# A change to a kernel

A Trainium2 kernel in Tile for eight cores. Each change is traced through the code before it is run; then its result is given, and at the end why.

## The inputs

From the reference program:

~~~python
D_MODEL = 1024
BATCH = 1
SEQ = 512
DEPTH = 2
CHUNK = 128
A_HEADS = 4
A_HEAD_DIM = D_MODEL // 8
A_WIDTH = A_HEADS * A_HEAD_DIM
POOL_WINDOWS = (2, 4, 8, 16)
POOL_GROUPS = len(POOL_WINDOWS)
POOL_DIM = D_MODEL // 8
B_WIDTH = POOL_GROUPS * POOL_DIM
MIX_WIDTH = A_WIDTH + B_WIDTH
IN_WIDTH = 2 * A_WIDTH + B_WIDTH
CONV_DIM = D_MODEL
CONV_WIDTH = 31
FFN_DIM = ((8 * D_MODEL // 3 + 127) // 128) * 128
FFN_CONV_WIDTH = 3
DEEPNORM_ALPHA = (2 * DEPTH) ** 0.25
DEEPNORM_BETA = (8 * DEPTH) ** -0.25
ADA_INIT = 0.5
LN_EPS = 1e-5
N_EVEN = (DEPTH + 1) // 2
N_ODD = DEPTH // 2
kernel_name = "hybrid_sgu_pool_conformer_deepnorm_adaln"
_first_inputs = setup_float32
_narrow_inputs = setup_float32
~~~

The reference program's inputs, by name, type and shape, before any split over the cores:

~~~text
x: bfloat16 [1, 512, 1024]
c: bfloat16 [1, 1024]
mix_ada_w: bfloat16 [2, 1024, 3072]
mix_ada_b: bfloat16 [2, 3072]
mix_ln_g: bfloat16 [2, 1024]
mix_ln_b: bfloat16 [2, 1024]
ab_w_in: bfloat16 [1, 1024, 1536]
ab_sgu_ln_g: bfloat16 [1, 512]
ab_sgu_ln_b: bfloat16 [1, 512]
ab_ws: bfloat16 [1, 4, 128, 128]
ab_bs: bfloat16 [1, 4, 128]
ab_pool_w: bfloat16 [1, 4, 128, 128]
ab_pool_scale: bfloat16 [1, 512]
ab_w_out: bfloat16 [1, 1024, 1024]
cv_w_in: bfloat16 [1, 1024, 2048]
cv_dw: bfloat16 [1, 31, 1024]
cv_dw_b: bfloat16 [1, 1024]
cv_ln_g: bfloat16 [1, 1024]
cv_ln_b: bfloat16 [1, 1024]
cv_w_out: bfloat16 [1, 1024, 1024]
ffn_ada_w: bfloat16 [2, 1024, 3072]
ffn_ada_b: bfloat16 [2, 3072]
ffn_w_up: bfloat16 [2, 1024, 5632]
ffn_dw: bfloat16 [2, 3, 5632]
ffn_dw_b: bfloat16 [2, 5632]
ffn_w_down: bfloat16 [2, 2816, 1024]
ffn_ln_g: bfloat16 [2, 1024]
ffn_ln_b: bfloat16 [2, 1024]
~~~

## The kernel

This version passes the check below.

~~~python
import contextlib
from concourse import mybir
import concourse.bass as bass
from concourse.replica_groups import PhysicalAddress, get_dma_mask_from_physical, logical_to_physical_core_id
BF = mybir.dt.bfloat16
F32 = mybir.dt.float32
AF = mybir.ActivationFunctionType
ALU = mybir.AluOpType
D = 1024
SEQ = 512
NC = 8
TOK = SEQ // NC
KT = D // 128
FH = 352
ALPHA = 4.0 ** 0.25
EPS = 1e-5
FW = [128, 128, 96]
WINDOWS = (2, 4, 8, 16)
TAPS = 31
ALL = ("core_a", "core_b", "hbm")
def input_shard_spec():
    return {
        "mix_ada_w": (None, None, ALL),
        "ffn_ada_w": (None, None, ALL),
        "mix_ada_b": (None, ALL),
        "ffn_ada_b": (None, ALL),
        "cv_dw": (None, None, ALL),
        "cv_dw_b": (None, ALL),
    }
def kernel(tc, ins, outs):
    with tc.sbuf_pool(name="const", bufs=1) as cp, tc.sbuf_pool(name="wts", bufs=1) as wp, \
            tc.sbuf_pool(name="work", bufs=1) as sb, tc.psum_pool(name="psum", bufs=8) as pp:
        with tc.manual_schedule():
            _emit(tc, ins, outs, cp, wp, sb, pp)
def _emit(tc, ins, outs, cp, wp, sb, pp):
    nc = tc.nc
    out = outs[0]
    G = [list(range(NC))]
    SYNC = mybir.DependencyInfo(mybir.DependencyClass.Sync, mybir.DependencyReason.DATA)
    pid_sp = nc.sync.partition_id()
    pid_dve = nc.vector.partition_id()
    def gate(later, earlier):
        tc.add_manual_dep(later.ins, earlier.ins.name, SYNC, reason="load pacing")
    def ps(shape, dt=F32):
        return pp.tile(shape, dt, tag="ps", name="ps")
    def load(o, i, after=None, eng=None):
        d = (eng or nc.sync).dma_start(out=o, in_=i)
        if after is not None:
            gate(d, after)
        return d
    rowsC = cp.tile([20, 128], BF, name="rowsC")
    load(rowsC[0:8, :], ins["c"].rearrange("o (k p) -> (o k) p", p=128))
    load(rowsC[8:14, :], ins["mix_ada_b"].rearrange("l (j p) -> (l j) p", p=128), eng=nc.scalar)
    load(rowsC[14:20, :], ins["ffn_ada_b"].rearrange("l (j p) -> (l j) p", p=128), eng=nc.scalar)
    pid_act = nc.scalar.partition_id()
    mhalf = cp.tile([128, 1], F32, name="mhalf")
    nc.gpsimd.memset(mhalf[:], -0.5)
    ones = cp.tile([128, 512], BF, name="ones")
    nc.vector.memset(ones[:], 1.0)
    junk = cp.tile([128, 8], F32, name="junk")
    nc.vector.memset(junk[:], 0.0)
    nc.scalar.activation(junk[:, 0:4], junk[:, 4:8], AF.Gelu_apprx_tanh)
    ident = cp.tile([128, 128], BF, name="ident")
    nc.gpsimd.memset(ident[:], 1.0)
    nc.gpsimd.affine_select(out=ident[:], in_=ident[:], compare_op=ALU.is_equal, fill=0.0, base=0, pattern=[[-1, 128]], channel_multiplier=1)
    eps2 = cp.tile([128, 2], F32, name="eps2")
    nc.vector.memset(eps2[:, 0:1], 0.0)
    nc.vector.memset(eps2[:, 1:2], EPS)
    comb = cp.tile([128, 2, 64], F32, name="comb")
    for q in range(2):
        nc.vector.tensor_tensor(comb[:, q, :], ident[:, 0:64], ident[:, 64:128], op=ALU.add)
    nc.vector.tensor_scalar(comb[:], comb[:], 0.5, None, op0=ALU.mult)
    onesd = cp.tile([128, 128], BF, name="onesd")
    nc.vector.memset(onesd[:], 1.0 / D)
    def warm(n, cols=512, dep=None):
        p = ps([128, 512])
        if dep is not None:
            nc.tensor.matmul(p[:, :64], onesd[:], dep, start=True, stop=True)
        for _ in range(n):
            nc.tensor.matmul(p[:, :cols], onesd[:], ones[:, :cols], start=True, stop=True)
    vc0 = cp.tile([32, 2, NC], F32, name="vc0")
    nc.gpsimd.memset(vc0[:], 1.0)
    nc.gpsimd.memset(vc0[:, 0, 0:2], 0.0)
    nc.gpsimd.memset(vc0[:, 1, 6:8], 0.0)
    nc.gpsimd.affine_select(out=vc0[:, 0, :], in_=vc0[:, 0, :], compare_op=ALU.is_ge, fill=0.0, base=15, pattern=[[0, NC]], channel_multiplier=-1)
    nc.gpsimd.affine_select(out=vc0[:, 1, :], in_=vc0[:, 1, :], compare_op=ALU.is_ge, fill=0.0, base=-16, pattern=[[0, NC]], channel_multiplier=1)
    bandc = cp.tile([128, 4, 128], BF, name="bandc")
    bandh = [cp.tile([32, 4, 128], BF, name=f"band{i}") for i in range(2)]
    for g, w in enumerate(WINDOWS):
        h = w // 2
        nc.gpsimd.affine_select(out=bandc[:, g, :], in_=ones[:, 0:128], compare_op=ALU.is_ge, fill=0.0, base=h, pattern=[[-1, 128]], channel_multiplier=1)
        nc.gpsimd.affine_select(out=bandc[:, g, :], in_=bandc[:, g, :], compare_op=ALU.is_ge, fill=0.0, base=h - 1, pattern=[[1, 128]], channel_multiplier=-1)
        nc.gpsimd.affine_select(out=bandh[0][:, g, :], in_=ones[0:32, 0:128], compare_op=ALU.is_ge, fill=0.0, base=h - 16, pattern=[[-1, 128]], channel_multiplier=1)
        nc.gpsimd.affine_select(out=bandh[1][:, g, :], in_=ones[0:32, 0:128], compare_op=ALU.is_ge, fill=0.0, base=h - 113, pattern=[[1, 128]], channel_multiplier=-1)
    zp = [sb.tile([128, SEQ + 2], BF, name=f"zp{i}") for i in range(6)]
    for i in range(6):
        nc.gpsimd.memset(zp[i][:, 0:1], 0.0)
        nc.gpsimd.memset(zp[i][:, SEQ + 1:SEQ + 2], 0.0)
    zc = sb.tile([128, SEQ + 30], BF, name="zc")
    nc.gpsimd.memset(zc[:, 0:15], 0.0)
    nc.gpsimd.memset(zc[:, SEQ + 15:], 0.0)
    ada_src = [ins["mix_ada_w"][0], ins["ffn_ada_w"][0], ins["mix_ada_w"][1], ins["ffn_ada_w"][1]]
    ada = [None] * 4
    def load_ada(i, after=None):
        ada[i] = wp.tile([128, KT, 384], BF, tag="ada", bufs=2, name="ada")
        return load(ada[i][:], ada_src[i].rearrange("(k p) f -> p k f", p=128), after)
    load_ada(0)
    par = pid_sp % 2
    par_dve = pid_dve % 2
    par_act = pid_act % 2
    xc = wp.tile([128, D], BF, name="xc")
    xh = wp.tile([32, D], BF, name="xh")
    x0 = ins["x"][0]
    load(xc[:], x0[bass.ds((pid_sp // 2) * 128, 128), :])
    load(xh[0:16, :], x0[bass.ds(((pid_sp // 2) * 128 + 496) % 512, 16), :])
    load(xh[16:32, :], x0[bass.ds(((pid_sp // 2) * 128 + 128) % 512, 16), :])
    win = wp.tile([128, 3, KT, 256], BF, tag="win", name="win")
    wsrc = ins["ab_w_in"][0].rearrange("(k p) (s c) -> p s k c", p=128, s=3)
    def load_win(i, ks, after=None):
        load(win[:, i, ks, :], wsrc[:, i, ks, bass.ds(par * 256, 256)], after)
    load_win(1, slice(0, 8))
    own2 = [bass.ds(par * 2, 2), bass.ds(2 - par * 2, 2)]
    rowsS = cp.tile([12, 128], BF, name="rowsS")
    for q, nm in enumerate(("ab_pool_scale", "ab_sgu_ln_g", "ab_sgu_ln_b")):
        load(rowsS[4 * q:4 * q + 4, :], ins[nm].rearrange("l (k p) -> (l k) p", p=128))
    load_win(2, slice(0, 4))
    pc = ps([128, 20], BF)
    nc.tensor.transpose(pc[:], rowsC[:], ident[:20, :20])
    warm(4)
    colC = cp.tile([128, 20], F32, name="colC")
    nc.vector.tensor_copy(colC[:], pc[:])
    th = cp.tile([128, 8], F32, name="th")
    nc.scalar.activation(th[:], colC[:, 0:8], AF.Tanh, scale=0.5)
    rowsA = cp.tile([80, 128], BF, name="rowsA")
    for nm, r0, n in (("mix_ln_g", 0, 16), ("mix_ln_b", 16, 16), ("ffn_ln_g", 32, 16), ("ffn_ln_b", 48, 16), ("cv_ln_g", 64, 8), ("cv_ln_b", 72, 8)):
        load(rowsA[r0:r0 + n, :], ins[nm].rearrange("l (k p) -> (l k) p", p=128), eng=nc.scalar)
    th2 = cp.tile([128, 8], F32, name="th2")
    nc.vector.scalar_tensor_tensor(th2[:], th[:], 1.0, colC[:, 0:8], op0=ALU.add, op1=ALU.mult)
    cs = cp.tile([128, 8], BF, name="cs")
    nc.vector.tensor_scalar(cs[:], th2[:], 0.5, None, op0=ALU.mult)
    brow = [8, 14, 11, 17]
    mod = [cp.tile([128, 24], F32, name=f"mod{i}") for i in range(4)]
    sc1 = [cp.tile([128, 8], F32, name=f"sc1_{i}") for i in range(4)]
    gt1 = [cp.tile([128, 8], F32, name=f"gt1_{i}") for i in range(4)]
    def own_mod(i):
        p = ps([128, 3])
        for j in range(3):
            o = p[:, j:j + 1]
            r0 = brow[i] + j
            nc.tensor.matmul(o, rowsC[:, :], ident[:20, r0:r0 + 1], start=True, stop=False)
            for k in range(KT):
                nc.tensor.matmul(o, ada[i][:, k, j * 128:(j + 1) * 128], cs[:, k:k + 1], start=False, stop=k == KT - 1)
        return p
    class Share:
        def __init__(self, i, after=None):
            self.i, self.after = i, after
            self.own = cp.tile([128, 3], F32, name=f"own{i}")
            self.got = cp.tile([128, NC, 3], F32, name=f"got{i}")
        def send(self, cc, sem, p=None):
            self.done = nc.scalar.copy(self.own[:], (own_mod(self.i) if p is None else p)[:])
            cc.remote_dma_broadcast_einops(self.got[:], self.own[:], remote_sem=sem, repeat="R p f -> S p R f")
        def alone(self, p=None):
            with tc.collective(replica_groups=G, shared_outs=[self.got[:]], sems=1) as cc:
                self.send(cc, cc.sems[0], p)
                cc.wait_inc(cc.sems[0], 16, acquire=[self.got[:]])
            return self.done, self.got
    def unpack_mod(eng, i, got):
        m = mod[i]
        eng.tensor_copy(m[:].rearrange("p (r j) -> p r j", j=3), got[:])
        eng.tensor_scalar(sc1[i][:], m[:, 8:16], 1.0, None, op0=ALU.add)
    def unpack_gate(eng, i):
        eng.tensor_scalar(gt1[i][:], mod[i][:, 16:24], 1.0, None, op0=ALU.add)
    bnc = cp.tile([128, 2, 128], BF, name="bnc")
    nc.vector.tensor_copy(bnc[:], bandc[:, bass.ds(par_dve * 2, 2), :])
    vh = cp.tile([32, 2], F32, name="vh")
    nc.vector.tensor_copy(vh[:], vc0[:, :, bass.ds(pid_dve, 1)].rearrange("p a b -> p (a b)"))
    bnh = cp.tile([32, 2, 128], BF, name="bnh")
    nc.vector.tensor_scalar(bnh[:], bandh[0][:, bass.ds(par_dve * 2, 2), :], vh[:, 0:1], None, op0=ALU.mult)
    nc.vector.scalar_tensor_tensor(bnh[:], bandh[1][:, bass.ds(par_dve * 2, 2), :], vh[:, 1:2], bnh[:], op0=ALU.mult, op1=ALU.add)
    pcnt = ps([128, 2, 128])
    nc.tensor.matmul(pcnt[:], ones[:, 0:128], bnc[:], start=True, stop=False)
    nc.tensor.matmul(pcnt[:], ones[0:32, 0:128], bnh[:], start=False, stop=True)
    rcnt = cp.tile([128, 2, 128], F32, name="rcnt")
    nc.vector.reciprocal(rcnt[:], pcnt[:])
    vg = sb.tile([128, 512], BF, name="vg")
    ug = sb.tile([128, 4, 64], BF, name="ug")
    act0 = sb.tile([128, KT, TOK], BF, name="act0")
    share0 = Share(0)
    got0 = share0.got
    front = contextlib.ExitStack()
    cc = front.enter_context(tc.collective(replica_groups=G, shared_outs=[got0[:], vg[:, 256:512], ug[:, 2:4, :], act0[:, 6:8, :]], sems=4))
    share0.send(cc, cc.sems[3])
    cc.wait_inc(cc.sems[3], 16, acquire=[got0[:]])
    p1 = share0.done
    xT = [ps([128, 4, 160], BF) for _ in range(2)]
    for k in range(KT):
        nc.tensor.transpose(xT[k // 4][:, k % 4, 0:128], xc[:, k * 128:(k + 1) * 128], ident[:])
        nc.tensor.transpose(xT[k // 4][:, k % 4, 128:160], xh[:, k * 128:(k + 1) * 128], ident[:32, :32])
    warm(4)
    load_win(2, slice(4, 8), p1)
    load_win(0, slice(0, 8))
    ws = cp.tile([64, 4, 128], BF, name="ws")
    bsr = cp.tile([1, 4, 64], BF, name="bsr")
    for q in range(2):
        load(ws[:, 2 * q:2 * q + 2, :], ins["ab_ws"][0][own2[q], bass.ds(par * 64, 64), :].rearrange("h p q -> p h q"))
    poolw = cp.tile([128, 2, 128], BF, name="poolw")
    load(poolw[:], ins["ab_pool_w"][0][own2[0]].rearrange("g c d -> c g d"))
    for q in range(2):
        load(bsr[:, 2 * q:2 * q + 2, :], ins["ab_bs"][:, own2[q], bass.ds(par * 64, 64)])
    wout = [wp.tile([128, KT, D], BF, name=f"wout{i}") for i in range(2)]
    def load_wout(i, qs, after=None):
        src = (ins["ab_w_out"] if i == 0 else ins["cv_w_out"])[0]
        row0 = [512 + par * 256, par * 256, 256 - par * 256, 768 - par * 256]
        for q in qs:
            rows = src[bass.ds(row0[q], 256), :] if i == 0 else src[256 * q:256 * q + 256, :]
            load(wout[i][:, 2 * q:2 * q + 2, :], rows.rearrange("(k p) f -> p k f", p=128), after)
            after = None
    wup = [wp.tile([128, KT, 2, FH], BF, name=f"wup{l}") for l in range(2)]
    wdn = [wp.tile([128, 3, D], BF, name=f"wdn{l}") for l in range(2)]
    def load_up(l, after=None, qs=range(2)):
        src = ins["ffn_w_up"][l].rearrange("(k p) (s c) -> p k s c", p=128, s=2)
        for q in qs:
            for s in range(2):
                load(wup[l][:, 4 * q:4 * q + 4, s, :], src[:, 4 * q:4 * q + 4, s, bass.ds(pid_sp * FH, FH)], after)
                after = None
    def load_dn(l, after=None):
        src = ins["ffn_w_down"][l]
        load(wdn[l][:, 0:2, :], src[bass.ds(pid_sp * FH, 256), :].rearrange("(j p) f -> p j f", p=128), after)
        load(wdn[l][0:96, 2, :], src[bass.ds(pid_sp * FH + 256, 96), :])
    gB = wp.tile([128, 512], BF, name="gB")
    bB = wp.tile([128, 512], BF, name="bB")
    def load_tail():
        for t, nm in ((gB, "ffn_ln_g"), (bB, "ffn_ln_b")):
            for hf in range(2):
                load(t[64 * hf:64 * hf + 64, :], ins[nm][1, 512 * hf:512 * hf + 512].partition_broadcast(64))
    wcv = wp.tile([128, KT, 2, 128], BF, name="wcv")
    def load_cv():
        src = ins["cv_w_in"][0].rearrange("(k p) (s c) -> p k s c", p=128, s=2)
        for s in range(2):
            load(wcv[:, :, s, :], src[:, :, s, bass.ds(pid_sp * 128, 128)])
    rowsF = cp.tile([16, FH], BF, name="rowsF")
    rowsV = cp.tile([32, 128], BF, name="rowsV")
    load_wout(0, [0])
    unpack_mod(nc.vector, 0, got0)
    unpack_gate(nc.gpsimd, 0)
    psm = ps([128, 12], BF)
    nc.tensor.transpose(psm[:], rowsS[:], ident[:12, :12])
    colA = cp.tile([128, 92], F32, name="colA")
    hx = sb.tile([128, KT, 160], BF, name="hx")
    for k in range(4):
        gx = nc.vector.tensor_scalar(hx[:, k, :], xT[0][:, k, :], sc1[0][:, k:k + 1], mod[0][:, k:k + 1], op0=ALU.mult, op1=ALU.add)
        nc.scalar.activation(hx[:, k + 4, :], xT[1][:, k, :], AF.Identity, bias=mod[0][:, k + 4:k + 5], scale=sc1[0][:, k + 4:k + 5])
    ax = [sb.tile([128, KT, TOK], BF, name=f"ax{i}") for i in range(3)] + [sb.tile([128, 4, 2, TOK], BF, name="ax3")]
    for q in range(2):
        nc.vector.tensor_scalar(ax[0][:, 4 * q:4 * q + 4, :], xT[q][:, :, bass.ds(par_dve * 64, 64)], ALPHA, None, op0=ALU.mult)
    pmh = cp.tile([32, 2, 128], BF, name="pmh")
    nc.vector.tensor_tensor(pmh[:], rcnt[0:32], bnh[:], op=ALU.mult)
    nc.vector.tensor_tensor(rcnt[:], rcnt[:], bnc[:], op=ALU.mult)
    pmc = cp.tile([128, 2, 128], BF, name="pmc")
    nc.vector.tensor_tensor(pmc[:], rcnt[:], ident[:].unsqueeze(1).to_broadcast([128, 2, 128]), op=ALU.subtract)
    pV = ps([128, 256])
    pZ = ps([128, 2, 160])
    pU = ps([128, 2, 128])
    KO = (0, 4, 1, 5, 2, 6, 3, 7)
    for k in KO:
        nc.tensor.matmul(pV[:], hx[:, k, 0:128], win[:, 1, k, :], start=k == 0, stop=k == 7)
    for k in KO:
        for g in range(2):
            nc.tensor.matmul(pZ[:, g, :], win[:, 2, k, g * 128:(g + 1) * 128], hx[:, k, :], start=(k == 0 and g == 0), stop=k == 7, skip_group_check=True)
    for k in KO:
        for h in range(2):
            nc.tensor.matmul(pU[:, h, :], win[:, 0, k, h * 128:(h + 1) * 128], hx[:, k, 0:128], start=(k == 0 and h == 0), stop=k == 7, skip_group_check=True)
    psm3, col3 = psm[:].rearrange("p (a k) -> p a k", k=4), colA[:, 80:92].rearrange("p (a k) -> p a k", k=4)
    nc.vector.tensor_copy(col3[:, :, 0:2], psm3[:, :, bass.ds(par_dve * 2, 2)])
    nc.vector.tensor_copy(col3[:, :, 2:4], psm3[:, :, bass.ds(2 - par_dve * 2, 2)])
    bst = sb.tile([128, 2, 6], F32, name="bst")
    gv = nc.scalar.activation(vg[:, 0:256], pV[:], AF.Gelu_apprx_tanh)
    nc.vector.bn_stats(bst[:, 0, :], vg[:, 0:256])
    zb = sb.tile([128, 2, 160], BF, name="zb")
    nc.vector.tensor_copy(zb[:], pZ[:])
    snd = sb.tile([128, 4, 64], BF, name="snd0")
    gu = nc.scalar.activation(snd[:, 0:2, :], pU[:, :, bass.ds(64 - par_act * 64, 64)], AF.Gelu_apprx_tanh)
    nc.scalar.activation(ug[:, 0:2, :], pU[:, :, bass.ds(par_act * 64, 64)], AF.Gelu_apprx_tanh)
    pWc = ps([128, 2, 128])
    pWh = ps([32, 2, 128])
    for g in range(2):
        nc.tensor.matmul(pWc[:, g, :], zb[:, g, 0:128], poolw[:, g, :], start=True, stop=True)
        nc.tensor.matmul(pWh[:, g, :], zb[:, g, 128:160], poolw[:, g, :], start=True, stop=True)
    zwc = sb.tile([128, 2, 128], BF, name="zwc")
    zwh = sb.tile([32, 2, 128], BF, name="zwh")
    nc.vector.tensor_copy(zwc[:], pWc[:])
    nc.vector.tensor_copy(zwh[:], pWh[:])
    pY = ps([128, 2, 128])
    for g in range(2):
        nc.tensor.matmul(pY[:, g, :], zwc[:, g, :], pmc[:, g, :], start=True, stop=False)
        nc.tensor.matmul(pY[:, g, :], zwh[:, g, :], pmh[:, g, :], start=False, stop=True)
    for g in range(2):
        gp = nc.scalar.activation(snd[:, 2 + g, :], pY[:, g, bass.ds(64 - par_act * 64, 64)], AF.Copy, scale=colA[:, 80 + g:81 + g])
    for g in range(2):
        nc.scalar.activation(act0[:, g, :], pY[:, g, bass.ds(par_act * 64, 64)], AF.Copy, scale=colA[:, 80 + g:81 + g])
    load_wout(0, [1], gv)
    load_wout(0, [2], gu)
    load_wout(0, [3])
    load(rowsF[0:12, :], ins["ffn_dw"].rearrange("l t (s c) -> (l t s) c", s=2)[:, bass.ds(pid_sp * FH, FH)])
    load(rowsF[12:16, :], ins["ffn_dw_b"].rearrange("l (s c) -> (l s) c", s=2)[:, bass.ds(pid_sp * FH, FH)])
    load(rowsV[0:31, :], ins["cv_dw"][0])
    load(rowsV[31:32, :], ins["cv_dw_b"][:, :])
    load_ada(1, gp)
    load_up(0, None, [0])
    for arm in tc.SwitchCoreId([mybir.EngineType.Pool], n=512):
        rank = arm.logical % NC
        first = arm.logical - rank
        me, you = (logical_to_physical_core_id(first + r, arm.node_id_4, trn_type="TRN2") for r in (rank, rank ^ 1))
        to = PhysicalAddress.from_phys(you, node_id=arm.node_id_4)
        mask = get_dma_mask_from_physical(me, you)
        for q, (o, i) in enumerate(((vg[:, 256:512], vg[:, 0:256]), (ug[:, 2:4, :], snd[:, 0:2, :]), (act0[:, 6:8, :], snd[:, 2:4, :]))):
            cc.remote_dma(o, i, remote_sem=cc.sems[q], local_sem=None, pid=to.pnc, routing_id=to.rid, dma_engine_mask=mask)
    cc.wait_inc(cc.sems[0], 16, acquire=[vg[:, 256:512]])
    cc.wait_inc(cc.sems[1], 16, acquire=[ug[:, 2:4, :]])
    cc.wait_inc(cc.sems[2], 16, acquire=[act0[:, 6:8, :]])
    front.close()
    pw = ps([128, 4, 64], BF)
    for h in range(4):
        nc.tensor.transpose(pw[:, h, :], ws[:, h, :], ident[:64, :64])
    wsT = cp.tile([128, 4, 64], BF, name="wsT")
    nc.vector.tensor_copy(wsT[:], pw[:])
    psw = ps([128, 4, 64])
    nc.tensor.matmul(psw[:], ones[:, 0:128], wsT[:], start=True, stop=True)
    pbs = ps([128, 4, 64])
    nc.tensor.matmul(pbs[:], ones[0:1, 0:128], bsr[:], start=True, stop=True)
    sgb = cp.tile([128, 4, 64], F32, name="sgb")
    nc.vector.tensor_tensor(sgb[:], psw[:], colA[:, 88:92].unsqueeze(2).to_broadcast([128, 4, 64]), op=ALU.mult)
    nc.vector.tensor_tensor(sgb[:], sgb[:], pbs[:], op=ALU.add)
    lng = [colA[:, 0:8], colA[:, 32:40], colA[:, 8:16], colA[:, 40:48]]
    lnb = [colA[:, 16:24], colA[:, 48:56], colA[:, 24:32], colA[:, 56:64]]
    hA = [cp.tile([128, 8], F32, name=f"hA{i}") for i in range(3)]
    hB = [cp.tile([128, 8], F32, name=f"hB{i}") for i in range(3)]
    aG = [cp.tile([128, 8], F32, name=f"aG{i}") for i in range(3)]
    aB = [cp.tile([128, 8], F32, name=f"aB{i}") for i in range(3)]
    def affine_h(i):
        eng = nc.gpsimd
        eng.tensor_tensor(hA[i][:], lng[i], sc1[i + 1][:], op=ALU.mult)
        eng.tensor_tensor(hB[i][:], lnb[i], sc1[i + 1][:], op=ALU.mult)
        eng.tensor_tensor(hB[i][:], hB[i][:], mod[i + 1][:, 0:8], op=ALU.add)
    def affine_a(i):
        eng = nc.gpsimd
        eng.tensor_scalar(aG[i][:], lng[i], ALPHA, None, op0=ALU.mult)
        eng.tensor_scalar(aB[i][:], lnb[i], ALPHA, None, op0=ALU.mult)
        unpack_gate(eng, i + 1)
        if i == 1:
            eng.tensor_scalar(gth[:], gt1[2][:], 0.5, None, op0=ALU.mult)
    ND = 7
    diagV = sb.tile([128, TAPS - ND, 128], BF, name="diagV")
    def fill_diag():
        for t in range(TAPS - ND):
            nc.vector.tensor_scalar(diagV[:, t, :], ident[:], colVh[:, t:t + 1], None, op0=ALU.mult)
    def rsqrt(v, n, dst, fillers=()):
        I32 = mybir.dt.int32
        y = sb.tile([128, n], F32, tag=f"nwy{n}", name="nwy")
        y3 = sb.tile([128, n], F32, tag=f"nwy3{n}", name="nwy3")
        t = sb.tile([128, n], F32, tag=f"nwt{n}", name="nwt")
        nc.vector.tensor_scalar(y[:].bitcast(I32), v.bitcast(I32), -0.5, 1597463007.0, op0=ALU.mult, op1=ALU.add)
        nc.vector.tensor_tensor(t[:], y[:], y[:], op=ALU.mult)
        nc.vector.tensor_scalar(y3[:], y[:], 0.375, None, op0=ALU.mult)
        for f in fillers[:1]:
            f()
        nc.vector.tensor_tensor(t[:], t[:], v, op=ALU.mult)
        for f in fillers[1:]:
            f()
        nc.vector.scalar_tensor_tensor(t[:], t[:], -10.0 / 3.0, t[:], op0=ALU.add, op1=ALU.mult)
        nc.vector.scalar_tensor_tensor(dst, t[:], 5.0, y3[:], op0=ALU.add, op1=ALU.mult)
    nc.vector.bn_stats(bst[:, 1, :], vg[:, 256:512])
    mv = sb.tile([128, 2], F32, name="mv")
    nc.vector.bn_aggr(mv[:], bst[:])
    ve = sb.tile([128, 1], F32, name="ve")
    nc.vector.tensor_scalar(ve[:], mv[:, 1:2], EPS, None, op0=ALU.add)
    rs = sb.tile([128, 1], F32, name="rs")
    nc.gpsimd.tensor_tensor(rs[:], ve[:], mhalf[:], op=ALU.pow)
    vc = sb.tile([128, 512], BF, name="vc")
    nc.vector.tensor_scalar(vc[:], vg[:], mv[:, 0:1], None, op0=ALU.subtract)
    gug = sb.tile([128, 4, 64], F32, name="gug")
    nc.vector.tensor_tensor(gug[:], ug[:], colA[:, 84:88].unsqueeze(2).to_broadcast([128, 4, 64]), op=ALU.mult)
    wss = sb.tile([128, 4, 64], BF, name="wss")
    nc.vector.tensor_scalar(wss[:], wsT[:], rs[:, 0:1], None, op0=ALU.mult)
    bug = sb.tile([128, 4, 64], F32, name="bug")
    nc.vector.tensor_tensor(bug[:], ug[:], sgb[:], op=ALU.mult)
    pM = ps([128, 4, 64])
    for h in range(4):
        nc.tensor.matmul(pM[:, h, :], vc[:, h * 128:(h + 1) * 128], wss[:, h, :], start=True, stop=True)
    mg = sb.tile([128, 4, 64], F32, name="mg")
    nc.vector.tensor_tensor(mg[:], pM[:], gug[:], op=ALU.mult)
    nc.vector.tensor_tensor(act0[:, 2:6, :], mg[:], bug[:], op=ALU.add)
    pa = ps([128, 80], BF)
    nc.tensor.transpose(pa[:], rowsA[:], ident[:80, :80])
    nc.vector.tensor_copy(colA[:, 0:80], pa[:])
    pf = ps([128, 3, 16], BF)
    for j in range(3):
        nc.tensor.transpose(pf[:FW[j], j, :], rowsF[:, j * 128:j * 128 + FW[j]], ident[:16, :16])
    colF = cp.tile([128, 3, 16], F32, name="colF")
    nc.vector.tensor_copy(colF[:, 0:2, :], pf[:, 0:2, :])
    nc.vector.tensor_copy(colF[:96, 2, :], pf[:96, 2, :])
    def bc(col, n=KT):
        return col.unsqueeze(2).to_broadcast([128, n, TOK])
    def bt(t, n=KT):
        return t.unsqueeze(1).to_broadcast([128, n, TOK])
    H = [slice(0, 4), slice(4, 8)]
    Q = [slice(2 * q, 2 * q + 2) for q in range(4)]
    def stats_mm(st, r, sq, hs):
        for k in range(hs.start, hs.stop):
            nc.tensor.matmul(st[:, 0, :], onesd[:], r[:, k, :], start=k == 0, stop=False, skip_group_check=True)
            nc.tensor.matmul(st[:, 1, :], onesd[:], sq[:, k, :], start=False, stop=k == KT - 1, skip_group_check=True)
    mubs = [None]
    def stats(st, centered):
        m2 = sb.tile([128, TOK], F32, tag="m2", name="m2")
        mub = sb.tile([128, TOK], BF, tag="mub", name="mub")
        nc.scalar.activation(m2[:], st[:, 0, :], AF.Square)
        nc.scalar.copy(mub[:], st[:, 0, :])
        mubs[0] = mub
        var = sb.tile([128, TOK], F32, tag="var", name="var")
        nc.vector.tensor_tensor(var[:], st[:, 1, :], m2[:], op=ALU.subtract)
        rstd = sb.tile([128, TOK], BF, tag="rstd", name="rstd")
        nc.vector.tensor_scalar(var[:], var[:], 0.0, EPS, op0=ALU.max, op1=ALU.add)
        rsqrt(var[:], TOK, rstd[:], [lambda: centered(H[0]), lambda: centered(H[1])])
        return rstd
    def center(xn, r, mub, hs):
        nc.vector.tensor_tensor(xn[:, hs, :], r[:, hs, :], bt(mub[:], 4), op=ALU.subtract)
    def scale(o, x, rstd, hs):
        nc.vector.tensor_tensor(o[:, hs, :], x[:, hs, :], bt(rstd[:], hs.stop - hs.start), op=ALU.mult)
    def out_proj(act, w, gate1, axi, mid=None, share=None):
        r = sb.tile([128, KT, TOK], BF, tag="r", name="r")
        sq = sb.tile([128, KT, TOK], BF, tag="sq", name="sq")
        py = [ps([128, 4, TOK]) for _ in range(2)]
        def part(hs, ks):
            for k in ks:
                for m in range(hs.start, hs.stop):
                    nc.tensor.matmul(py[m // 4][:, m % 4, :], w[:, k, m * 128:(m + 1) * 128], act[:, k, :], start=k == 0 and m % 4 == 0, stop=k == KT - 1, skip_group_check=True)
        for q in range(3):
            for hs in H:
                part(hs, range(2 * q, 2 * q + 2))
        st = ps([128, 2, TOK])
        for hs in H:
            part(hs, range(6, 8))
        warm(4)
        p = mid() if mid is not None else None
        t = sb.tile([128, 4, TOK], BF, tag="opt", name="opt")
        for m in range(4):
            nc.scalar.activation(t[:, m, :], py[1][:, m, :], AF.Copy, scale=gate1[:, 4 + m:5 + m])
        for m in range(4):
            nc.vector.scalar_tensor_tensor(r[:, m, :], py[0][:, m, :], gate1[:, m:m + 1], axi[:, m, :], op0=ALU.mult, op1=ALU.add)
        nc.scalar.activation(sq[:, H[0], :], r[:, H[0], :], AF.Square)
        nc.vector.tensor_tensor(r[:, H[1], :], t[:], axi[:, H[1], :], op=ALU.add)
        nc.vector.tensor_tensor(sq[:, H[1], :], r[:, H[1], :], r[:, H[1], :], op=ALU.mult)
        if share is not None:
            share(p)
        for hs in H:
            stats_mm(st, r, sq, hs)
        return r, st
    def norm_send(r, st, i, warms):
        warm(warms[0])
        xc = sb.tile([128, KT, TOK], BF, tag="xc_", name="xc")
        xn = sb.tile([128, KT, TOK], BF, tag="xn", name="xn")
        h = sb.tile([128, KT, TOK], BF, tag="h", name="h")
        def centered(hs):
            center(xc, r, mubs[0], hs)
            for q in range(hs.start // 2, hs.stop // 2):
                nc.gpsimd.tensor_tensor(h[:, Q[q], :], xc[:, Q[q], :], bc(hA[i][:, Q[q]], 2), op=ALU.mult)
        rstd = stats(st, centered)
        warm(warms[1], dep=xc[:, 0, :])
        warm(warms[2], dep=rstd[:])
        ha = [sb.tile([128, NC, 2 * TOK], BF, tag=f"hall{q}", name="hall") for q in range(4)]
        last = None
        with tc.collective(replica_groups=G, shared_outs=[t[:] for t in ha], sems=4) as cc:
            scale(h, h, rstd, Q[0])
            for q, hs in enumerate(Q):
                if q < 3:
                    scale(h, h, rstd, Q[q + 1])
                last = nc.vector.tensor_tensor(h[:, hs, :], h[:, hs, :], bc(hB[i][:, hs], 2), op=ALU.add)
                cc.remote_dma_broadcast_einops(ha[q][:], h[:, hs, :].rearrange("p k t -> p (k t)"), remote_sem=cc.sems[q], repeat="R p f -> S p R f")
            for q in range(4):
                cc.wait_inc(cc.sems[q], 16, acquire=[ha[q][:]])
        affine_a(i)
        warm(warms[3], dep=h[:, 0, :])
        warm(warms[4], dep=h[:, 4, :])
        for hs in H:
            scale(xn, xc, rstd, hs)
        for k in range(KT):
            nc.scalar.activation(ax[3][:, k % 4, k // 4, :] if i == 2 else ax[i + 1][:, k, :], xn[:, k, :], AF.Identity, bias=aB[i][:, k:k + 1], scale=aG[i][:, k:k + 1])
        va = [t[:].rearrange("p c (k t) -> p c k t", t=TOK) for t in ha]
        return (lambda k: va[k // 2][:, :, k % 2, :]), last
    def ffn(l, hk, gate1, axi, extra=None):
        act = sb.tile([128, 3, SEQ], BF, tag="fact", name="fact")
        tl = [(j, s) for j in range(3) for s in range(2)]
        pu = [None] * 6
        def up(i, ks):
            j, s = tl[i]
            if pu[i] is None:
                pu[i] = ps([128, SEQ])
            for k in ks:
                nc.tensor.matmul(pu[i][:FW[j], :], wup[l][:, k, s, j * 128:j * 128 + FW[j]], hk(k), start=k == 0, stop=k == KT - 1)
        def tap(j, s, t):
            col = (l * 3 + t) * 2 + s
            return colF[:FW[j], j, col:col + 1]
        def bias(j, s):
            return colF[:FW[j], j, 12 + l * 2 + s:13 + l * 2 + s]
        gl = [None] * 3
        acc = [None] * 6
        vv = [None] * 3
        def center_tap(i):
            j, s = tl[i]
            w = FW[j]
            nc.scalar.copy(zp[i][:w, 1:SEQ + 1], pu[i][:w, :])
            acc[i] = sb.tile([128, SEQ], F32, tag="acc", name="acc", bufs=3)
            nc.scalar.activation(acc[i][:w, :], pu[i][:w, :], AF.Identity, bias=bias(j, s), scale=tap(j, s, 1))
        def side_taps(i):
            j, s = tl[i]
            w = FW[j]
            a_, o = acc[i], acc[i]
            nc.vector.scalar_tensor_tensor(a_[:w, :], zp[i][:w, 0:SEQ], tap(j, s, 0), a_[:w, :], op0=ALU.mult, op1=ALU.add)
            if s == 1:
                o = vv[j] = sb.tile([128, SEQ], BF, tag="vv", name="vv")
            nc.vector.scalar_tensor_tensor(o[:w, :], zp[i][:w, 2:SEQ + 2], tap(j, s, 2), a_[:w, :], op0=ALU.mult, op1=ALU.add)
        def gelu(j):
            w = FW[j]
            gl[j] = sb.tile([128, SEQ], BF, tag="gl", name="gl", bufs=2)
            nc.scalar.activation(gl[j][:w, :], acc[2 * j][:w, :], AF.Gelu_apprx_tanh)
        def gated(j):
            w = FW[j]
            nc.vector.tensor_tensor(act[:w, j, :], vv[j][:w, :], gl[j][:w, :], op=ALU.mult)
        pd = [None] * KT
        def down(m, js):
            if pd[m] is None:
                pd[m] = ps([128, SEQ])
            for j in js:
                w = FW[j]
                nc.tensor.matmul(pd[m][:], wdn[l][:w, j, m * 128:(m + 1) * 128], act[:w, j, :], start=j == 0, stop=j == 2)
        for ks in (range(0, 2), range(2, 4), range(4, 8)):
            for i in range(3):
                up(i, ks)
        for i in range(3, 6):
            up(i, range(8))
        center_tap(0)
        center_tap(1)
        side_taps(0)
        side_taps(1)
        gelu(0)
        gated(0)
        for i in (2, 3, 4):
            center_tap(i)
            side_taps(i)
        gelu(1)
        gated(1)
        center_tap(5)
        side_taps(5)
        gelu(2)
        gated(2)
        order = range(KT) if l == 0 else [0, 4, 1, 5, 2, 6, 3, 7]
        early = order[:6]
        for m in early:
            down(m, [0])
        for m in early:
            down(m, [1])
        r = sb.tile([128, KT, TOK], BF, tag="r", name="r")
        sq = sb.tile([128, KT, TOK], BF, tag="sq", name="sq")
        P = [slice(2 * q, 2 * q + 2) for q in range(4)]
        rcv = [sb.tile([128, NC, (hs.stop - hs.start) * TOK], BF, tag=f"rcv{q}", name="rcv") for q, hs in enumerate(P)]
        snd = [sb.tile([128, NC, hs.stop - hs.start, TOK], BF, tag=f"snd{q}", name="snd") for q, hs in enumerate(P)]
        last = None
        with tc.collective(replica_groups=G, shared_outs=[t[:] for t in rcv] + ([extra.got[:]] if extra else []), sems=5 if extra else 4) as cc:
            for q, hs in enumerate(P):
                for n in range(hs.start, hs.stop):
                    m = order[n]
                    down(m, [2] if n < 6 else [0, 1, 2])
                    o = snd[q][:, :, n - hs.start, :]
                    i_ = pd[m][:].rearrange("p (c t) -> p c t", t=TOK)
                    if n in (0, 2, 5, 7):
                        nc.scalar.activation(o, i_, AF.Copy, scale=gate1[:, m:m + 1])
                    else:
                        last = nc.vector.tensor_scalar(o, i_, gate1[:, m:m + 1], None, op0=ALU.mult)
                cc.remote_dma_broadcast_einops(rcv[q][:], snd[q][:].rearrange("p c m t -> p c (m t)"), remote_sem=cc.sems[q], rearrange="R p S f -> S p R f")
            if extra:
                extra.send(cc, cc.sems[4])
            for q in range(4):
                cc.wait_inc(cc.sems[q], 16, acquire=[rcv[q][:]])
            if extra:
                cc.wait_inc(cc.sems[4], 16, acquire=[extra.got[:]])
        if extra:
            extra.after()
        if l == 1:
            return rcv
        st = ps([128, 2, TOK])
        for q, hs in enumerate(P):
            pr = ps([128, hs.stop - hs.start, TOK])
            prf = pr[:].rearrange("p m t -> p (m t)")
            nc.tensor.matmul(prf, ident[:], axi[:, hs, :], start=True, stop=False)
            for c in range(NC):
                nc.tensor.matmul(prf, ident[:], rcv[q][:, c, :], start=False, stop=c == NC - 1)
            nc.vector.tensor_copy(r[:, hs, :], pr[:])
            nc.scalar.activation(sq[:, hs, :], pr[:], AF.Square)
        for hs in P:
            stats_mm(st, r, sq, hs)
        return r, st, last
    def late_columns():
        pv = ps([128, 32], BF)
        nc.tensor.transpose(pv[:], rowsV[:], ident[:32, :32])
        nc.vector.tensor_copy(colV[:], pv[:])
        nc.vector.tensor_scalar(colVh[:], colV[:], 0.5, None, op0=ALU.mult)
        return own_mod(1)
    colV = cp.tile([128, 32], F32, name="colV")
    colVh = cp.tile([128, 32], F32, name="colVh")
    def mod1(p):
        done, got = Share(1).alone(p)
        load_up(0, done, [1])
        unpack_mod(nc.gpsimd, 1, got)
        affine_h(0)
    r, st = out_proj(act0, wout[0], gt1[0][:], ax[0], late_columns, mod1)
    hk, last = norm_send(r, st, 0, (5, 1, 4, 1, 0))
    fill_diag()
    load_dn(0, last)
    load_ada(2)
    load_ada(3)
    load_cv()
    load_wout(1, range(4))
    gth = cp.tile([128, 8], F32, name="gth")
    def mod2():
        unpack_mod(nc.gpsimd, 2, share2.got)
        affine_h(1)
    share2 = Share(2, mod2)
    r, st, last = ffn(0, hk, gt1[1], ax[1], share2)
    hk, last = norm_send(r, st, 1, (5, 1, 4, 2, 0))
    load_up(1, last)
    pGA = {sd: [ps([128, 256]) for _ in range(2)] for sd in (1, 0)}
    def in_proj1(ks, sd, th):
        for k in ks:
            nc.tensor.matmul(pGA[sd][th][:], wcv[:, k, sd, :], hk(k)[:, 4 * th:4 * th + 4, :], start=k == 0, stop=k == KT - 1)
    for q in range(3):
        for sd in (1, 0):
            for th in range(2):
                in_proj1(range(2 * q, 2 * q + 2), sd, th)
    tg = sb.tile([128, SEQ], F32, name="tg")
    ca = sb.tile([128, SEQ], F32, name="ca")
    for th in range(2):
        cols = slice(256 * th, 256 * th + 256)
        for sd in (1, 0):
            in_proj1(range(6, 8), sd, th)
        nc.scalar.activation(tg[:, cols], pGA[1][th][:], AF.Tanh, scale=0.5)
        nc.vector.scalar_tensor_tensor(zc[:, 15 + 256 * th:271 + 256 * th], tg[:, cols], 1.0, pGA[0][th][:], op0=ALU.add, op1=ALU.mult)
    pC = [ps([128, SEQ]) for _ in range(2)]
    parts = (slice(0, 240), slice(240, 512))
    for q, c in enumerate(parts):
        n = c.stop - c.start
        for t in range(TAPS - ND):
            nc.tensor.matmul(pC[q][:, :n], diagV[:, t, :], zc[:, c.start + t:c.stop + t], start=t == 0, stop=t == TAPS - ND - 1)
    t0 = TAPS - ND
    for c in parts:
        nc.scalar.activation(ca[:, c], zc[:, c.start + t0:c.stop + t0], AF.Identity, bias=colV[:, 31:32], scale=colVh[:, t0:t0 + 1])
    zs = sb.tile([128, NC, TOK], BF, name="zs")
    zsf = zs[:].rearrange("p c t -> p (c t)")
    for t in range(t0 + 1, TAPS):
        for c in parts:
            nc.vector.scalar_tensor_tensor(ca[:, c], zc[:, c.start + t:c.stop + t], colVh[:, t:t + 1], ca[:, c], op0=ALU.mult, op1=ALU.add)
    for q, c in enumerate(parts):
        last = nc.vector.tensor_tensor(zsf[:, c], pC[q][:, :c.stop - c.start], ca[:, c], op=ALU.add)
    share3 = Share(3)
    zr = sb.tile([128, NC, TOK], BF, name="zr")
    with tc.collective(replica_groups=G, shared_outs=[zr[:], share3.got[:]], sems=2) as cc:
        cc.remote_dma_broadcast_einops(zr[:], zs[:], remote_sem=cc.sems[0], rearrange="R p S f -> S p R f")
        cc.wait_inc(cc.sems[0], 16, acquire=[zr[:]])
        warm(4)
        sqz = sb.tile([128, KT, TOK], BF, tag="sq", name="sq")
        nc.vector.tensor_tensor(sqz[:, H[0], :], zr[:, H[0], :], zr[:, H[0], :], op=ALU.mult)
        nc.scalar.activation(sqz[:, H[1], :], zr[:, H[1], :], AF.Square)
        st = ps([128, 2, TOK])
        stats_mm(st, zr, sqz, slice(0, 8))
        zn = sb.tile([128, KT, TOK], BF, tag="xc_", name="zn")
        zl = sb.tile([128, KT, TOK], BF, tag="h", name="zl")
        def centered(hs):
            center(zn, zr, mubs[0], hs)
            nc.gpsimd.tensor_tensor(zl[:, hs, :], zn[:, hs, :], bc(colA[:, 64 + hs.start:64 + hs.stop], 4), op=ALU.mult)
        rstd = stats(st, centered)
        warm(7)
        share3.send(cc, cc.sems[1])
        cc.wait_inc(cc.sems[1], 16, acquire=[share3.got[:]])
    load_dn(1, share3.done)
    load_tail()
    unpack_mod(nc.gpsimd, 3, share3.got)
    affine_h(2)
    warm(6, dep=rstd[:])
    tz = sb.tile([128, KT, TOK], F32, name="tz")
    act1 = sb.tile([128, KT, TOK], BF, name="act1")
    for hs in H:
        scale(zl, zl, rstd, hs)
    for hs in H:
        nc.vector.tensor_tensor(zl[:, hs, :], zl[:, hs, :], bc(colA[:, 72 + hs.start:72 + hs.stop], 4), op=ALU.add)
        nc.scalar.activation(tz[:, hs, :], zl[:, hs, :], AF.Tanh, scale=0.5)
    for hs in H:
        nc.vector.scalar_tensor_tensor(act1[:, hs, :], tz[:, hs, :], 1.0, zl[:, hs, :], op0=ALU.add, op1=ALU.mult)
    r, st = out_proj(act1, wout[1], gth[:], ax[2])
    hk, last = norm_send(r, st, 2, (5, 1, 4, 2, 0))
    xall = wp.tile([128, 2, NC, 256], BF, tag="win", name="xall")
    nc.gpsimd.memset(xall[:], 0.0)
    rcv = ffn(1, hk, gt1[3], ax[3])
    po = [ps([128, 128]) for _ in range(4)]
    bst = sb.tile([128, 4, 6], F32, name="bstf")
    for q in range(4):
        nc.tensor.matmul(po[q][:], ax[3][:, q, :, :].rearrange("p h t -> p (h t)"), ident[:], start=True, stop=False)
        for c in range(NC):
            nc.tensor.matmul(po[q][:], rcv[q][:, c, :], ident[:], start=False, stop=c == NC - 1)
        nc.vector.bn_stats(bst[:, q, :], po[q][:])
    mvf = sb.tile([128, 2], F32, name="mvf")
    nc.vector.bn_aggr(mvf[:], bst[:].rearrange("p q s -> p (q s)"))
    pc = ps([128, 2])
    combf = comb[:].rearrange("p q f -> p (q f)")
    nc.tensor.matmul(pc[:], combf, eps2[:], start=True, stop=False)
    nc.vector.scalar_tensor_tensor(mvf[:, 1:2], mvf[:, 0:1], mvf[:, 0:1], mvf[:, 1:2], op0=ALU.mult, op1=ALU.add)
    nc.tensor.matmul(pc[:], combf, mvf[:], start=False, stop=True)
    muf = sb.tile([128, 2], F32, name="muf")
    nc.vector.tensor_copy(muf[:], pc[:])
    vf = sb.tile([128, 1], F32, name="vf")
    nc.vector.scalar_tensor_tensor(vf[:], muf[:, 0:1], muf[:, 0:1], muf[:, 1:2], op0=ALU.mult, op1=ALU.subtract)
    nc.vector.tensor_scalar(vf[:], vf[:], -1.0, EPS, op0=ALU.mult, op1=ALU.max)
    rsf = sb.tile([128, 1], F32, name="rsf")
    nc.gpsimd.tensor_tensor(rsf[:], vf[:], mhalf[:], op=ALU.pow)
    xg = sb.tile([128, 512], F32, tag="acc", name="xg", bufs=3)
    xo = sb.tile([128, 512], BF, name="xo")
    C = [slice(0, 256), slice(256, 512)]
    for hf, c in enumerate(C):
        for q in range(2 * hf, 2 * hf + 2):
            d = slice(128 * q, 128 * q + 128)
            nc.vector.scalar_tensor_tensor(xg[:, d], po[q][:], muf[:, 0:1], gB[:, d], op0=ALU.subtract, op1=ALU.mult)
        nc.vector.scalar_tensor_tensor(xo[:, c], xg[:, c], rsf[:, 0:1], bB[:, c], op0=ALU.mult, op1=ALU.add)
    with tc.collective(replica_groups=G, shared_outs=[xall[:]], sems=2) as cc:
        for arm in tc.SwitchCoreId([mybir.EngineType.Pool], n=512):
            rank = arm.logical % NC
            first = arm.logical - rank
            phys = [logical_to_physical_core_id(first + r, arm.node_id_4, trn_type="TRN2") for r in range(NC)]
            masks = [get_dma_mask_from_physical(p, phys[0]) for p in phys]
            to = PhysicalAddress.from_phys(phys[0], node_id=arm.node_id_4)
            for q, c in enumerate(C):
                cc.remote_dma(xall[:, q, rank, :], xo[:, c], remote_sem=cc.sems[q], local_sem=None, pid=to.pnc, routing_id=to.rid, dma_engine_mask=masks[rank])
            if rank == 0:
                for q in range(2):
                    cc.wait_inc(cc.sems[q], sum(bin(m).count("1") for m in masks), acquire=[xall[:, q, :, :]])
    for q in range(2):
        for hf, eng in ((0, nc.sync), (1, nc.scalar)):
            cols = slice(hf * 512 + q * 256, hf * 512 + q * 256 + 256)
            eng.dma_start(out=out[0][:, cols].rearrange("(c p) f -> p c f", p=64), in_=xall[64 * hf:64 * hf + 64, q, :, :])
~~~

## The check

Each version is built for the chip and then run in the instruction-level simulator with its race detector on. The run must end, and the outputs must be finite and agree with the reference within bounds. A version can fail by a data race, a semaphore race, a deadlock, NaN or inf, wrong values, a read of memory that it has not written, or a refusal by the build. The simulator fills memory that was never written with NaN and refuses most reads of bytes that still belong to an earlier tile. Tile gives a tile its slot at its first write; tiles of one tag take their slots in the order in which the code first writes them, while other ready work may be reordered; a deadlock over slots is found when the kernel is built.

## Change 1, to the kernel above

~~~diff
--- before.py
+++ after.py
@@ -126,14 +126,12 @@
     load_win(2, slice(0, 4))
     pc = ps([128, 20], BF)
     nc.tensor.transpose(pc[:], rowsC[:], ident[:20, :20])
-    warm(4)
+    warm(6)
     colC = cp.tile([128, 20], F32, name="colC")
     nc.vector.tensor_copy(colC[:], pc[:])
     th = cp.tile([128, 8], F32, name="th")
     nc.scalar.activation(th[:], colC[:, 0:8], AF.Tanh, scale=0.5)
     rowsA = cp.tile([80, 128], BF, name="rowsA")
-    for nm, r0, n in (("mix_ln_g", 0, 16), ("mix_ln_b", 16, 16), ("ffn_ln_g", 32, 16), ("ffn_ln_b", 48, 16), ("cv_ln_g", 64, 8), ("cv_ln_b", 72, 8)):
-        load(rowsA[r0:r0 + n, :], ins[nm].rearrange("l (k p) -> (l k) p", p=128), eng=nc.scalar)
     th2 = cp.tile([128, 8], F32, name="th2")
     nc.vector.scalar_tensor_tensor(th2[:], th[:], 1.0, colC[:, 0:8], op0=ALU.add, op1=ALU.mult)
     cs = cp.tile([128, 8], BF, name="cs")
@@ -157,7 +155,7 @@
             self.own = cp.tile([128, 3], F32, name=f"own{i}")
             self.got = cp.tile([128, NC, 3], F32, name=f"got{i}")
         def send(self, cc, sem, p=None):
-            self.done = nc.scalar.copy(self.own[:], (own_mod(self.i) if p is None else p)[:])
+            self.done = (nc.vector.tensor_copy if self.i == 0 else nc.scalar.copy)(self.own[:], (own_mod(self.i) if p is None else p)[:])
             cc.remote_dma_broadcast_einops(self.got[:], self.own[:], remote_sem=sem, repeat="R p f -> S p R f")
         def alone(self, p=None):
             with tc.collective(replica_groups=G, shared_outs=[self.got[:]], sems=1) as cc:
@@ -177,11 +175,6 @@
     bnh = cp.tile([32, 2, 128], BF, name="bnh")
     nc.vector.tensor_scalar(bnh[:], bandh[0][:, bass.ds(par_dve * 2, 2), :], vh[:, 0:1], None, op0=ALU.mult)
     nc.vector.scalar_tensor_tensor(bnh[:], bandh[1][:, bass.ds(par_dve * 2, 2), :], vh[:, 1:2], bnh[:], op0=ALU.mult, op1=ALU.add)
-    pcnt = ps([128, 2, 128])
-    nc.tensor.matmul(pcnt[:], ones[:, 0:128], bnc[:], start=True, stop=False)
-    nc.tensor.matmul(pcnt[:], ones[0:32, 0:128], bnh[:], start=False, stop=True)
-    rcnt = cp.tile([128, 2, 128], F32, name="rcnt")
-    nc.vector.reciprocal(rcnt[:], pcnt[:])
     vg = sb.tile([128, 512], BF, name="vg")
     ug = sb.tile([128, 4, 64], BF, name="ug")
     act0 = sb.tile([128, KT, TOK], BF, name="act0")
@@ -192,11 +185,25 @@
     share0.send(cc, cc.sems[3])
     cc.wait_inc(cc.sems[3], 16, acquire=[got0[:]])
     p1 = share0.done
-    xT = [ps([128, 4, 160], BF) for _ in range(2)]
+    for nm, r0, n in (("mix_ln_g", 0, 16), ("mix_ln_b", 16, 16), ("ffn_ln_g", 32, 16), ("ffn_ln_b", 48, 16), ("cv_ln_g", 64, 8), ("cv_ln_b", 72, 8)):
+        load(rowsA[r0:r0 + n, :], ins[nm].rearrange("l (k p) -> (l k) p", p=128), eng=nc.gpsimd)
+    rowsF = cp.tile([16, FH], BF, name="rowsF")
+    rowsV = cp.tile([32, 128], BF, name="rowsV")
+    load(rowsF[0:12, :], ins["ffn_dw"].rearrange("l t (s c) -> (l t s) c", s=2)[:, bass.ds(pid_sp * FH, FH)], eng=nc.gpsimd)
+    load(rowsF[12:16, :], ins["ffn_dw_b"].rearrange("l (s c) -> (l s) c", s=2)[:, bass.ds(pid_sp * FH, FH)], eng=nc.gpsimd)
+    load(rowsV[0:31, :], ins["cv_dw"][0], eng=nc.gpsimd)
+    load(rowsV[31:32, :], ins["cv_dw_b"][:, :], eng=nc.gpsimd)
+    pcnt = ps([128, 2, 128])
+    nc.tensor.matmul(pcnt[:], ones[:, 0:128], bnc[:], start=True, stop=False)
+    nc.tensor.matmul(pcnt[:], ones[0:32, 0:128], bnh[:], start=False, stop=True)
+    rcnt = cp.tile([128, 2, 128], F32, name="rcnt")
+    nc.vector.reciprocal(rcnt[:], pcnt[:])
+    xT = [ps([128, 3, 160]) for _ in range(3)]
     for k in range(KT):
-        nc.tensor.transpose(xT[k // 4][:, k % 4, 0:128], xc[:, k * 128:(k + 1) * 128], ident[:])
-        nc.tensor.transpose(xT[k // 4][:, k % 4, 128:160], xh[:, k * 128:(k + 1) * 128], ident[:32, :32])
-    warm(4)
+        o, st = xT[k // 3][:, k % 3, :], k % 3 == 0
+        nc.tensor.matmul(o[:, 0:128], xc[:, k * 128:(k + 1) * 128], ident[:], start=st, stop=True, skip_group_check=True)
+        nc.tensor.matmul(o[:, 128:160], xh[:, k * 128:(k + 1) * 128], ident[:32, :32], start=False, stop=True, skip_group_check=True)
+    warm(2)
     load_win(2, slice(4, 8), p1)
     load_win(0, slice(0, 8))
     ws = cp.tile([64, 4, 128], BF, name="ws")
@@ -205,8 +212,6 @@
         load(ws[:, 2 * q:2 * q + 2, :], ins["ab_ws"][0][own2[q], bass.ds(par * 64, 64), :].rearrange("h p q -> p h q"))
     poolw = cp.tile([128, 2, 128], BF, name="poolw")
     load(poolw[:], ins["ab_pool_w"][0][own2[0]].rearrange("g c d -> c g d"))
-    for q in range(2):
-        load(bsr[:, 2 * q:2 * q + 2, :], ins["ab_bs"][:, own2[q], bass.ds(par * 64, 64)])
     wout = [wp.tile([128, KT, D], BF, name=f"wout{i}") for i in range(2)]
     def load_wout(i, qs, after=None):
         src = (ins["ab_w_out"] if i == 0 else ins["cv_w_out"])[0]
@@ -238,21 +243,25 @@
         src = ins["cv_w_in"][0].rearrange("(k p) (s c) -> p k s c", p=128, s=2)
         for s in range(2):
             load(wcv[:, :, s, :], src[:, :, s, bass.ds(pid_sp * 128, 128)])
-    rowsF = cp.tile([16, FH], BF, name="rowsF")
-    rowsV = cp.tile([32, 128], BF, name="rowsV")
     load_wout(0, [0])
+    for q in range(2):
+        load(bsr[:, 2 * q:2 * q + 2, :], ins["ab_bs"][:, own2[q], bass.ds(par * 64, 64)])
     unpack_mod(nc.vector, 0, got0)
     unpack_gate(nc.gpsimd, 0)
     psm = ps([128, 12], BF)
     nc.tensor.transpose(psm[:], rowsS[:], ident[:12, :12])
     colA = cp.tile([128, 92], F32, name="colA")
     hx = sb.tile([128, KT, 160], BF, name="hx")
-    for k in range(4):
-        gx = nc.vector.tensor_scalar(hx[:, k, :], xT[0][:, k, :], sc1[0][:, k:k + 1], mod[0][:, k:k + 1], op0=ALU.mult, op1=ALU.add)
-        nc.scalar.activation(hx[:, k + 4, :], xT[1][:, k, :], AF.Identity, bias=mod[0][:, k + 4:k + 5], scale=sc1[0][:, k + 4:k + 5])
+    for k in range(KT):
+        o, i, c = hx[:, k, :], xT[k // 3][:, k % 3, :], slice(k, k + 1)
+        if k // 3 == 1:
+            nc.scalar.activation(o, i, AF.Identity, bias=mod[0][:, c], scale=sc1[0][:, c])
+        else:
+            nc.vector.tensor_scalar(o, i, sc1[0][:, c], mod[0][:, c], op0=ALU.mult, op1=ALU.add)
     ax = [sb.tile([128, KT, TOK], BF, name=f"ax{i}") for i in range(3)] + [sb.tile([128, 4, 2, TOK], BF, name="ax3")]
-    for q in range(2):
-        nc.vector.tensor_scalar(ax[0][:, 4 * q:4 * q + 4, :], xT[q][:, :, bass.ds(par_dve * 64, 64)], ALPHA, None, op0=ALU.mult)
+    for q in (0, 2, 1):
+        n = min(3, KT - 3 * q)
+        nc.vector.tensor_scalar(ax[0][:, 3 * q:3 * q + n, :], xT[q][:, 0:n, bass.ds(par_dve * 64, 64)], ALPHA, None, op0=ALU.mult)
     pmh = cp.tile([32, 2, 128], BF, name="pmh")
     nc.vector.tensor_tensor(pmh[:], rcnt[0:32], bnh[:], op=ALU.mult)
     nc.vector.tensor_tensor(rcnt[:], rcnt[:], bnc[:], op=ALU.mult)
@@ -261,7 +270,7 @@
     pV = ps([128, 256])
     pZ = ps([128, 2, 160])
     pU = ps([128, 2, 128])
-    KO = (0, 4, 1, 5, 2, 6, 3, 7)
+    KO = (0, 3, 1, 2, 4, 6, 5, 7)
     for k in KO:
         nc.tensor.matmul(pV[:], hx[:, k, 0:128], win[:, 1, k, :], start=k == 0, stop=k == 7)
     for k in KO:
@@ -300,12 +309,8 @@
         nc.scalar.activation(act0[:, g, :], pY[:, g, bass.ds(par_act * 64, 64)], AF.Copy, scale=colA[:, 80 + g:81 + g])
     load_wout(0, [1], gv)
     load_wout(0, [2], gu)
-    load_wout(0, [3])
-    load(rowsF[0:12, :], ins["ffn_dw"].rearrange("l t (s c) -> (l t s) c", s=2)[:, bass.ds(pid_sp * FH, FH)])
-    load(rowsF[12:16, :], ins["ffn_dw_b"].rearrange("l (s c) -> (l s) c", s=2)[:, bass.ds(pid_sp * FH, FH)])
-    load(rowsV[0:31, :], ins["cv_dw"][0])
-    load(rowsV[31:32, :], ins["cv_dw_b"][:, :])
-    load_ada(1, gp)
+    load_wout(0, [3], gp)
+    load_ada(1)
     load_up(0, None, [0])
     for arm in tc.SwitchCoreId([mybir.EngineType.Pool], n=512):
         rank = arm.logical % NC
@@ -324,6 +329,7 @@
         nc.tensor.transpose(pw[:, h, :], ws[:, h, :], ident[:64, :64])
     wsT = cp.tile([128, 4, 64], BF, name="wsT")
     nc.vector.tensor_copy(wsT[:], pw[:])
+    warm(4)
     psw = ps([128, 4, 64])
     nc.tensor.matmul(psw[:], ones[:, 0:128], wsT[:], start=True, stop=True)
     pbs = ps([128, 4, 64])
~~~

### Trace

1. The hunks, in order.
   - a: `warm(4)` becomes `warm(6)`, and the six `rowsA` loads leave the Activation queue.
   - b: `send` copies `own` on VectorE when `i == 0`.
   - c: `pcnt` and `rcnt` move below the share; tag "ps" order changes.
   - d: the `rowsA`, `rowsF` and `rowsV` loads go to `eng=nc.gpsimd`, with `pid_sp` offsets kept for `rowsF`.
   - e: `xT` becomes three fp32 tiles `[128, 3, 160]`, filled by matmuls against `ident`; the later warm becomes `warm(2)`.
   - f: the `bsr` loads move after `load_wout(0, [0])`.
   - g: the `hx` and `ax[0]` loops run over three tiles, and `KO` changes.
   - h: `load_wout(0, [3], gp)`, with `load_ada(1)` ungated.
   - i: `warm(4)` is added before `psw`.

2. Hunks a and i add matmuls of `onesd` and `ones` into a fresh `ps` tile, 512 fp32 = 2 KiB, one bank. Both operands are memset earlier. Each matmul has `start=True`, and nobody reads the tile. What remains is the slot count, taken in step 6.

3. Hunk b. Is the VectorE copy legal? It reads one PSUM tensor `[128, 3]` fp32 and writes SBUF `own0` in fp32. The Trainium skill's PSUM page allows VectorE to read PSUM. The broadcast reads `self.own` under the same name, so its dependency follows the VectorE writer. `p1 = share0.done` is now a VectorE instruction, and `load_win(2, slice(4, 8), p1)` gates on it. That copy needs only `own_mod(0)`: `rowsC`, `ada[0]`, `cs`. All of those are loaded earlier on SP and Activation, so the gated SP load is not upstream of its own gate.

4. Hunk e. One `xT` tile is 3 * 160 * 4 = 1920 bytes, within a 2048-byte bank. For k=0, `xT[0][:, 0, 0:128]` has `start=True`, which clears the bank's bits; the halo matmul then writes columns 128:160 with `start=False` onto clear bits and overwrites. For k=1 and k=2, columns 160:320 and 320:480 also meet clear bits. For k=3, k//3 = 1 and k % 3 = 0, so `start=True` in the next tile. For k=7, the tile is 2, index 1, `start=False`, with k=6 having cleared. Every column is written once, so nothing is accumulated onto stale data.

   The main operand is `xc` `[128, 128]` against `ident` `[128, 128]`; the halo operand is `xh` `[32, 128]` against `ident[:32, :32]`, K=32, output `[128, 32]`. Both give the transpose of bf16 data, and an identity product keeps each value. `xT[2][:, 2, :]` is never written; step 5 tests whether it is read.

5. Hunk g. With k from 0 to 7, k=0..2 and k=6..7 run on VectorE, and k=3..5 on ScalarE. Each reads `xT[k // 3][:, k % 3, :]`, which is the tile written for k. `ax[0]`: q=0 gives n=3 and 0:3; q=2 gives n = min(3, 2) = 2 and 6:8; q=1 gives 3:6. The unwritten third of `xT[2]` is left out by `0:n`. `xT[1]` is read by ScalarE for `hx` and by VectorE for `ax[0]`; both are accesses of one tile, so Tile orders that pair. `KO` is (0, 3, 1, 2, 4, 6, 5, 7), a permutation starting at 0 and ending at 7, which agrees with `start=k == 0` and `stop=k == 7`. The local `st` is rebound by `r, st = out_proj(...)` before it is used as a tile.

6. Slots of "ps", eight in all. In first-write order: pc 0, warm 1, own 2, pcnt 3, xT 4 to 6, warm 7, psm 8, pV 9, pZ 10, pU 11, pWc 12, pWh 13, pY 14, pw 15, warm 16, psw 17, pbs 18. pcnt's slot is freed by `reciprocal`, which precedes the `hx` work on VectorE. The slot of xT[0] is freed by its `hx` and `ax[0]` reads, and these precede `zb`. The second warm's slot is freed after its own matmuls, psm's by the `col3` copies, and pV's by `gv`. No release waits on a later allocation, so no slot cycle appears.

7. Hunk c: `rcnt` is first read by `pmh`, after the moved `reciprocal`. `bnc` and `bnh` are written before it. Closed.

8. Hunks f and h. `bsr` is first read by the `pbs` matmul, after its loads. `gp` is assigned in the loop `for g in range(2)` before `load_wout(0, [3], gp)`. `gp` needs pY, built from `poolw`, `win` and `rowsS`, all issued on SP before the gate, so SP does not block its own producer. `load_ada(1)` takes the second of `bufs=2`; `load_ada(0)` holds the first.

9. Hunk d, the plain loads. `rowsA` has 16+16+16+16+8+8 = 80 rows, and `rowsV` 31+1 = 32; only the issuing queue changes. The copies are BF to BF, which the skill's DMA page lets GpSimd issue. The readers `pa`, `pf` and late `pv` come after them and use the same names.

10. Hunk d, the dynamic loads: `load(rowsF[0:12, :], ...[:, bass.ds(pid_sp * FH, FH)], eng=nc.gpsimd)`, and the same for rows 12:16. Whose value is `pid_sp`? It comes from `pid_sp = nc.sync.partition_id()`, a value made on the Sync engine. The removed lines issued these loads through `load`'s default, `nc.sync`, so the value and the issuer agreed. Now the issuer is Pool.

    Is there a Pool copy of the id? The kernel makes `pid_sp`, `pid_dve` and `pid_act`, and nothing calls `nc.gpsimd.partition_id()`. Where Pool needed the core's identity, the code used `tc.SwitchCoreId([mybir.EngineType.Pool], n=512)`. Each engine has its own instruction stream and sequencer, as the Trainium skill's architecture overview states, and runtime values are cached per engine. An offset `pid_sp * FH` on a Pool DMA therefore names an expression held by SP, with nothing in the printed code to carry it to Pool. The other dynamic offsets match their engine: `par_dve` in VectorE operands, `par_act` in ScalarE operands, `pid_sp` and `par` in SP loads.

    The printed lines do not show how the builder treats the mismatch. An expression bound to another engine's register has no legal encoding in Pool's stream, so refusal is the likeliest result. If it were lowered with Pool's own unset register, `rowsF` would take the wrong columns and give wrong values, or an access out of bounds.

11. Weighing. The PSUM packing, slots, gates and index maps close. The one open fault is the Pool DMA addressed by a Sync engine value, and it is met while the kernel is being built, before anything runs. Wrong values come second, should the builder accept the value. A pass would need the id to be usable on any engine, which the three separate per-engine calls speak against. The forecast is a refusal by the build at the first `rowsF` load.

Verdict before the run: the build refuses it (chance of passing: 24 in 100).

### Result

The version was refused by the build.

~~~text
AssertionError: Invalid engine Pool for AP AP(tensor=DRamTensorHandle(name='ffn_dw', shape=VecI64([2, 3, 5632]), dtype=dt.bfloat16, base_partition=0, manual_sbuf_range=None, manual_base_name=None, donated_from=None), offset=RuntimeValue(val=BinaryOp(left=RuntimeValue(val=RegisterHandle(name="SP_tmp_partition_id_108", engine=SP), min_val=0, max_val=7, guaranteed_mod_val=0, out_of_modulus=1), right=RuntimeValue(val=352, min_val=352, max_val=352, guaranteed_mod_val=0, out_of_modulus=352), op=mult), min_val=0, max_val=2464, guaranteed_mod_val=0, out_of_modulus=352), ap=[[2816, 12], [1, 352]], const_val=None, runtime_checks=(), dep_tracking_offset=None)
~~~

## Trying a fix

Step 10 found it: "Invalid engine Pool" names a `ffn_dw` offset of `SP_tmp_partition_id_108` times 352, which is `pid_sp * FH`. The `ffn_dw_b` load has the same slip. Pool needs its own id, which keeps both loads on the queue the change chose.

~~~diff
--- before.py
+++ after.py
@@ -54,4 +54,5 @@
     load(rowsC[14:20, :], ins["ffn_ada_b"].rearrange("l (j p) -> (l j) p", p=128), eng=nc.scalar)
     pid_act = nc.scalar.partition_id()
+    pid_pool = nc.gpsimd.partition_id()
     mhalf = cp.tile([128, 1], F32, name="mhalf")
     nc.gpsimd.memset(mhalf[:], -0.5)
@@ -190,6 +191,6 @@
     rowsF = cp.tile([16, FH], BF, name="rowsF")
     rowsV = cp.tile([32, 128], BF, name="rowsV")
-    load(rowsF[0:12, :], ins["ffn_dw"].rearrange("l t (s c) -> (l t s) c", s=2)[:, bass.ds(pid_sp * FH, FH)], eng=nc.gpsimd)
-    load(rowsF[12:16, :], ins["ffn_dw_b"].rearrange("l (s c) -> (l s) c", s=2)[:, bass.ds(pid_sp * FH, FH)], eng=nc.gpsimd)
+    load(rowsF[0:12, :], ins["ffn_dw"].rearrange("l t (s c) -> (l t s) c", s=2)[:, bass.ds(pid_pool * FH, FH)], eng=nc.gpsimd)
+    load(rowsF[12:16, :], ins["ffn_dw_b"].rearrange("l (s c) -> (l s) c", s=2)[:, bass.ds(pid_pool * FH, FH)], eng=nc.gpsimd)
     load(rowsV[0:31, :], ins["cv_dw"][0], eng=nc.gpsimd)
     load(rowsV[31:32, :], ins["cv_dw_b"][:, :], eng=nc.gpsimd)
~~~

Both dynamic Pool loads now take their offset from a Pool value with the same range, 0 to 2464, so `rowsF` receives the same columns. The patch adds no tile and no wait. The remaining risks are that the Pool id meets some limit of the builder, or that the refusal hid a fault in the three-tile `xT` packing or the "ps" order. Both were recounted and close, so a pass is likely. Chance of passing: 86 in 100.

The patched version passed the check.

The pass confirms that a Pool-made id is accepted as the offset of both `rowsF` loads and that the refusal hid no second fault that the check finds. The patch cures the fault for the check, adds no wait between engines and gives up no part of the change. The other hunks passed together, none was tested alone, and the patched version was not run on a chip.

## Why change 1 failed

The deciding rule comes from the message and is borne out by the pass: an address held in a register must be used on the engine that owns the register. Before the change the two `rowsF` loads went through `load`'s default, `nc.sync`, so `pid_sp` and the issuer agreed. The `rowsA` and `rowsV` loads have static addresses, so their move to Pool raised no such question.

On a chip. The build refuses this version, so no program exists and nothing reaches a chip.

The trace in hindsight. The forecast was right, and by the right cause: step 10 decided it, naming the SP value, the Pool issuer and the first `rowsF` load. Step 10 left the builder's treatment of the mismatch open and guessed at wrong columns as an alternative; the message settles this as a refusal.

Step 6 holds: no release waits on a later allocation. Step 3 is wrong in a detail: `cs` is computed on VectorE from `th2`, not loaded, and `own_mod` also reads `ident`. Step 8 is wrong in a detail: `rowsS` does not go into pY, it reaches `gp` through the scale taken from `colA`. Step 9 says that only the issuing queue changes, but the moved loads also stand at another place in the code, still before their readers. None of these details changes the conclusion of its step. The patched version keeps the repacked `xT`, the moved `pcnt`, the changed `KO` and all the loads that were moved to Pool, so its pass supports the conclusions of steps 2 to 9 in the simulator.

To carry over. When a DMA or another instruction is moved to another engine, check that every register value in the offsets of its operands, such as a `partition_id()` result, belongs to that same engine; static addresses do not raise this question.
